# Two-layer transformer: grouped-query attention and squared-ReLU MLP with seven-product matrix multiplication

A Trainium2 kernel in Tile, and a series of changes to it. Each change is traced through the code, then its result is given.

Each layer runs attention, then `wo_phase`, then an MLP whose up and down projections replace eight half-size block products by seven. In the projections and the MLP each fp32 operand is split into a high and a low F32R part, and three matmuls per step accumulate the product in PSUM. In `mlp_up` a loop over 16 blocks of `FB` columns loads raw weights on the sync queue (block 0's are loaded and combined in `up_first`), splits and combines them in `weights`, runs the products in `tokens`, and stores seven hidden tiles per block to DRAM. The pool `ur` has three slots of tag `r`, `uq` has one slot each of `q0` and `q1`, the `uw` tiles alternate by `b % 2`, and `h` has `HB` = 11 slots. Data dependences and slot releases become semaphore waits, and `follow` also keeps the products in code order on the PE.

## The inputs

The reference program's inputs, by name, type and shape:

~~~text
x_prompt: float32 [1, 1024, 1024]
x_sample: float32 [8, 16, 1024]
cache_k_a: float32 [1, 8, 128, 4, 64]
cache_v_a: float32 [1, 8, 128, 4, 64]
cache_k_b: float32 [8, 128, 4, 64]
cache_v_b: float32 [8, 128, 4, 64]
g_attn: float32 [2, 1024]
g_mlp: float32 [2, 1024]
w_qkv_a: float32 [1, 1024, 1536]
g_q_a: float32 [1, 64]
g_k_a: float32 [1, 64]
sink_a: float32 [1, 16]
w_o_a: float32 [1, 1024, 1024]
g_kv: float32 [1024]
w_kv: float32 [1024, 512]
g_k_b: float32 [64]
w_q_b: float32 [1, 1024, 1024]
g_q_b: float32 [1, 64]
rel_bias_b: float32 [1, 16, 257]
w_o_b: float32 [1, 1024, 1024]
w_up: float32 [2, 1024, 4096]
w_down: float32 [2, 4096, 1024]
~~~

## The kernel

This version passes the check below. Parts that the changes do not touch are left out, as marked.

~~~python
from contextlib import ExitStack, nullcontext
import numpy as np
import concourse.bass as bass
import concourse.tile as tile
from concourse import mybir
F32 = mybir.dt.float32
F32R = mybir.dt.float32r
AF = mybir.ActivationFunctionType
ALU = mybir.AluOpType
AX = mybir.AxisListType
PE = mybir.EngineType.PE
P = 128
D = 1024
KC = D // P
NT = 8
ST = NT
NTILE = NT + 1
H = 16
KV = 4
G = 4
HD = 64
FF = 4096
FB = 256
NFB = FF // FB
SIDE = (0, 1, 6, 2, 3, 4, 5)
HB = 11
RORDER = (0, 1, 5, 2, 3, 6, 4)
EPS = 1e-6
BIG = 1e30
NREL = 257
SLOPES = [float(np.float32(2.0) ** np.float32(-8.0 * h / H)) for h in range(1, H + 1)]
C_BA = 0
C_SA = 256
C_SL2 = 544
C_SLS = 560
C_OH = 564
C_W = 568
def shape_constants():
# ... lines 39 to 47 left out
    for hh in range(4):
        for b in range(2):
            r = slice(b * 64 + hh * 16, b * 64 + hh * 16 + 16)
            sa[r, b * P : (b + 1) * P] = P + i[:, None] - np.arange(P)[None, :]
            sa[r, 256 + b * 16 : 256 + b * 16 + 16] = np.abs(i[:, None] - i[None, :])
# ... lines 53 to 58 left out
def halves(t):
    return [t[:, 0:4], t[:, 4:8]]
class Build:
    def __init__(self, tc, ins, outs):
        self.tc = tc
        self.nc = tc.nc
        self.ins = ins
        self.outs = outs
    def psum(self, role, shape, name):
        pool, tag = self.roles[role]
        return pool.tile(shape, F32, tag=tag, name=name)
    def psum_pools(self, st, name, banks, roles):
        pools = {}
        for tag, (bufs, _) in banks.items():
            pools[tag] = st.enter_context(
                self.tc.tile_pool(
# ... lines 75 to 77 left out
            )
        self.roles = {r: (pools[t], t) for r, t in roles.items()}
    def pool(self, st, name, bufs=1, side=None):
        return st.enter_context(
            self.tc.tile_pool(name=name, bufs=bufs, side=side, reuse_waits="tile")
        )
    def pad(self, st, name, n, side=None):
        self.pool(st, name, side=side).tile([P, n], F32, tag="pad", name="pad")
    def split(self, hi, lo, src, hi_eng="act", lo_eng="dve"):
        nc = self.nc
        if hi_eng == "act":
            a = nc.scalar.copy(hi, src)
        elif hi_eng == "pool":
            a = nc.gpsimd.tensor_copy(hi, src)
        else:
            a = nc.vector.tensor_copy(hi, src)
        e = nc.vector if lo_eng == "dve" else nc.gpsimd
        return a, e.tensor_tensor(lo, src, hi.bitcast(F32), ALU.subtract)
    def raw(self, shape):
        self.nraw += 1
        pool, tag = self.raws[self.nraw % len(self.raws)]
        return pool.tile(shape, F32, tag=tag, name=tag, bufs=2)
    def load_block(self, dst, w, n0, g, ks=range(0, KC, 2), first=False):
        nc = self.nc
        wr = w.rearrange("(k p) n -> p k n", p=P)
# ... lines 103 to 110 left out
    def load_wo(self, dst, w, half, ks):
        for k in ks:
            raw = self.raw([P, D])
            r0 = (half * 4 + k) * P
            self.nc.sync.dma_start(raw, w[r0 : r0 + P, :])
            self.split(dst[:, 0, k, :], dst[:, 1, k, :], raw, "pool" if "G" in self.engs else "act", lo_eng="pool" if "w" in self.engs else "dve")
    def eng(self, c):
        return self.nc.gpsimd if c in self.engs else self.nc.vector
    def wo_proj(self, ps, oh, ol, w, nn, ks=range(4)):
        nc = self.nc
        for k in ks:
            nc.tensor.matmul(ps, oh[:, k, :], w[:, 0, k, nn], start=(k == 0), stop=False)
            nc.tensor.matmul(ps, oh[:, k, :], w[:, 1, k, nn], start=False, stop=False)
            nc.tensor.matmul(ps, ol[:, k, :], w[:, 0, k, nn], start=False, stop=(k == 3))
    def split_g(self, hi, lo, raw, g, k0, first=False):
        nc = self.nc
        for k in range(raw.shape[1]):
# ... lines 128 to 135 left out
    def wslot(self, kc=KC, n=512):
        self.nw += 1
        return self.wa[(self.nw + 1) % 2].tile([P, 2, kc, n], F32R, tag="w", name="w")
    def stats(self, small, junk, x, t):
        nc = self.nc
        ssq = small.tile([P, 1], F32, tag="xssq", name="xssq")
        nc.scalar.activation(junk, x, AF.Square, accum_out=ssq)
        nc.vector.tensor_scalar(self.vx[:, t : t + 1], ssq, 1.0 / D, EPS, ALU.mult, ALU.add)
# ... lines 144 to 151 left out
    def proj(self, ps, ah, al, w, ks=range(KC)):
        nc = self.nc
        for k in ks:
            a, b = ah[k // 4][:, k % 4, :], al[k // 4][:, k % 4, :]
            nc.tensor.matmul(ps, a, w[:, 0, k, :], start=(k == 0), stop=False)
            nc.tensor.matmul(ps, a, w[:, 1, k, :], start=False, stop=False)
            nc.tensor.matmul(ps, b, w[:, 0, k, :], start=False, stop=(k == KC - 1))
    def q_stage1(self, work, small, ps, t, nb, fold):
# ... lines 160 to 162 left out
        qr = work.tile([P, 8, HD], F32, tag="qr", name="qr", bufs=self.qrb)
        nc.scalar.activation(qn, ps3, AF.Square)
        nc.scalar.copy(qr, ps3)
        ssq = small.tile([P, 8], F32, tag="qssq", name="qssq")
        nc.vector.tensor_reduce(ssq, qn, AX.X, ALU.add)
        ms = small.tile([P, 8], F32, tag="qms", name="qms")
# ... lines 169 to 174 left out
        rs = small.tile([P, 8], F32, tag="qrs", name="qrs")
# ... lines 176 to 178 left out
    def q_stage2(self, qpool, qr, t):
        pt = self.transpose_pairs(qr, 4)
        qT = qpool.tile([P, 2, G, P], F32R, tag="qT", name="qT", bufs=2)
# ... lines 182 to 191 left out
    def transpose_pairs(self, x, n):
        pt = self.psum("q", [P, n, P], "ps_q")
        xf = x.rearrange("p h d -> p (h d)")
        for i in range(n):
            self.nc.tensor.transpose(pt[:, i, :], xf[:, i * P : (i + 1) * P], self.ident)
        return pt
    def stack(self, src, even, odd):
        a, b = slice(0, 64), slice(64, 128)
        self.split(even[a], even[b], src[a])
        self.split(odd[b], odd[a], src[b])
    def kv_stage1(self, work, small, ps, t, gk, gq8, gkq8, vst, kout, vout):
        nc = self.nc
        ps3 = ps[:, 0:256].rearrange("p (h d) -> p h d", d=HD)
        kw = work.tile([P, 2, KV, HD], F32, tag="kw", name="kw")
# ... lines 206 to 217 left out
        ssq = small.tile([P, KV], F32, tag="kssq", name="kssq")
        nc.vector.tensor_reduce(ssq, kn, AX.X, ALU.add)
        ms = small.tile([P, KV], F32, tag="kms", name="kms")
        nc.vector.tensor_scalar(ms, ssq, self.ex[:, t : t + 1], 1.0 / HD, ALU.add, ALU.mult)
        rs = small.tile([P, KV], F32, tag="krs", name="krs")
# ... lines 223 to 230 left out
    def k_stack(self, work, kn, gq8):
        nc = self.nc
        ks = work.tile([P, KV, HD], F32, tag="ks", name="ks")
        nc.vector.tensor_tensor(ks, kn, gq8.unsqueeze(1).to_broadcast([P, KV, HD]), ALU.mult)
        return ks
# ... lines 236 to 249 left out
    def p_split(self, apool, get):
# ... lines 251 to 254 left out
        pth = apool.tile([P, G * P], F32R, tag="pth", name="pth")
        ptl = apool.tile([P, G * P], F32R, tag="ptl", name="ptl")
        self.split(pth, ptl, pt.rearrange("p h q -> p (h q)"))
        return pth, ptl
    def pv_mm(self, pv, v, pts, first, last):
        self.nc.tensor.matmul(pv, v, pts[0], start=first, stop=False)
        self.nc.tensor.matmul(pv, v, pts[1], start=False, stop=last)
# ... lines 262 to 269 left out
    def pv_store(self, apool, pv, dst, j):
        nc = self.nc
        t = apool.tile([P, 512], F32, tag="pvt", name="pvt", bufs=2)
# ... lines 273 to 278 left out
    def pv_out(self, apool, pv, oT, j):
        nc = self.nc
        t = apool.tile([64, 2, 2, P], F32, tag="pvt", name="pvt", bufs=1)
# ... lines 282 to 290 left out
    def score_a(self, apool, small, t, j, qT, probs):
        nc = self.nc
        t0 = max(0, t - 1)
        W = (t - t0 + 1) * P
        bias = self.cst[:, C_BA + 256 - W : C_BA + 256]
        mn = small.tile([P, G], F32, tag="mn", name="mn")
        l = small.tile([P, G], F32, tag="l", name="l")
        p = apool.tile([P, G, 256], F32, tag="p", name="p", bufs=self.pb)
# ... lines 299 to 325 left out
    def sink_norm(self, small, nm, sink, l, n):
        nc = self.nc
        sd = small.tile([P, G], F32, tag="sd", name="sd")[:, :n]
        nc.vector.tensor_tensor(sd, nm, sink, ALU.add)
        se = small.tile([P, G], F32, tag="se", name="se")[:, :n]
        nc.scalar.activation(se, sd, AF.Exp)
        nc.vector.tensor_tensor(l, l, se, ALU.add)
        li = small.tile([P, G], F32, tag="li", name="li")[:, :n]
        self.mark = nc.vector.reciprocal(li, l)
        return li
    def score_b(self, apool, small, t, j, qT, probs):
# ... lines 337 to 342 left out
        l = small.tile([P, G, 2], F32, tag="l", name="l")
        li = small.tile([P, G], F32, tag="li", name="li")
        def mm(out, i, sl, n):
            for v in range(2):
                nc.tensor.matmul(
                    out, qT[:, i, :], self.KT[:, sl : sl + n, j, v, :],
                    start=(v == 0), stop=(v == 1),
                )
        for i2 in range(0, G, 2):
# ... lines 352 to 363 left out
            mn = small.tile([P, 2, 2], F32, tag="mnb", name="mnb")
# ... lines 365 to 376 left out
            for i in range(2):
                h = i2 + i
                p = apool.tile([P, 640], F32, tag="p", name="p", bufs=self.pb)
# ... lines 380 to 399 left out
    def score_w(self, apool, small, t, j, qT, probs):
# ... lines 401 to 404 left out
        W = nk * P
        ps = []
        l = small.tile([P, G], F32, tag="l", name="l")
        li = small.tile([P, G], F32, tag="li", name="li")
        for i2 in range(0, G, 2):
# ... lines 410 to 416 left out
            mn = small.tile([P, 2, 2], F32, tag="mnb", name="mnb")
# ... lines 418 to 427 left out
            for i in range(2):
                h = i2 + i
                p = apool.tile([P, 640], F32, tag="p", name="p", bufs=self.pb)
# ... lines 431 to 443 left out
    def spill_sample(self, layer, nb, qTs):
        for j in range(2):
            self.nc.sync.dma_start(
                self.qT8d[layer][2 * nb + j], qTs[j].rearrange("p h q -> p (h q)").bitcast(F32)
            )
    def unit(self, up, small, layer, bp, j, v8, gq8, cache_k, cache_v):
        nc = self.nc
        kc = up.tile([P, 2, HD], F32, tag="kc", name="kc")
        nc.sync.dma_start(kc, cache_k[2 * bp : 2 * bp + 2, :, j, :].rearrange("b k d -> k b d"))
        vc = up.tile([P, 2, P], F32R, tag="vc", name="vc")
        vh, vl = vc[:, :, 0:HD], vc[:, :, HD:P]
        vr = up.tile([P, 2, HD], F32, tag="vr", name="vr")
        nc.sync.dma_start(vr, cache_v[2 * bp : 2 * bp + 2, :, j, :].rearrange("b k d -> k b d"))
        qu = up.tile([P, 2, P], F32R, tag="qu", name="qu")
# ... lines 458 to 461 left out
        kb = up.tile([P, 288], F32R, tag="kb", name="kb")
# ... lines 463 to 467 left out
        else:
            bias = up.tile([P, 288], F32, tag="ub", name="ub")
# ... lines 470 to 480 left out
        else:
            ks = up.tile([P, 2, P], F32R, tag="uks", name="uks")
# ... lines 483 to 495 left out
        mn = small.tile([P, 1], F32, tag="smn", name="smn")
        pn = up.tile([P, P], F32, tag="pn", name="pn")
        nc.gpsimd.memset(pn, 0.0)
        p = up.tile([P, 288], F32, tag="sp", name="sp") if layer == 0 else bias
        l = small.tile([P, 1], F32, tag="sl", name="sl")
# ... lines 501 to 507 left out
        else:
            nc.vector.tensor_tensor_reduce(s, s, bias, 1.0, BIG, ALU.add, ALU.min, mn)
            nc.scalar.activation(p, s, AF.Exp, bias=mn, scale=-1.0, accum_out=l)
            li = small.tile([P, 1], F32, tag="sli", name="sli")
# ... lines 512 to 520 left out
        pts = up.tile([P, 2, 2, P], F32R, tag="pts", name="pts")
# ... lines 522 to 533 left out
        t = up.tile([64, 2, P], F32, tag="uot", name="uot")
        nc.scalar.copy(t, po[64:P])
        nc.vector.tensor_tensor(t, po[0:64], t, ALU.add)
        so = up.tile([P, 2, 32], F32, tag="so", name="so")
# ... lines 538 to 544 left out
    def load_gvec(self, pool, g, tag, mul=None):
        t = pool.tile([P, HD], F32, tag=tag, name=tag)
        self.nc.sync.dma_start(t, g.partition_broadcast(P))
        if mul is not None:
            self.nc.vector.tensor_scalar(t, t, mul, None, ALU.mult)
        return t
    def x_in(self, t):
        return self.xp_in[t * P : (t + 1) * P, :] if t < NT else self.xs_in
    def norm(self, small, junk, x):
        nc = self.nc
        ssq = small.tile([P, 1], F32, tag="mssq", name="mssq")
        nc.scalar.activation(junk, x, AF.Square, accum_out=ssq)
        ms = small.tile([P, 1], F32, tag="mms", name="mms")
        nc.vector.tensor_scalar(ms, ssq, 1.0 / D, EPS, ALU.mult, ALU.add)
        rs = small.tile([P, 1], F32, tag="mrs", name="mrs")
        nc.gpsimd.tensor_tensor(rs, ms, self.mhalf[:, 0:1], ALU.pow)
        return nc.vector.scalar_tensor_tensor(x, x, rs, self.gb, ALU.mult, ALU.mult)
    def wo_phase(self, layer, sx, x8, wo):
        nc = self.nc
        with ExitStack() as st:
# ... lines 565 to 569 left out
            def O(t, z):
# ... lines 571 to 573 left out
                if len(xs) % 5 < 2:
                    xs[t] = self.rawp.tile([P, D], F32, tag="raw", name="x")
                else:
                    xs[t] = work.tile([P, D], F32, tag="x", name="x", bufs=3)
# ... lines 578 to 582 left out
            def second():
                self.last = work.tile([P, 4, P], F32, tag="o2", name="o2")
                return self.last
            def load_o(t, z):
                o = work.tile([P, 4, P], F32, tag=f"o{z}", name="o")
                self.load_halves(layer, 1, t, o, second, nc.vector)
                oh = work.tile([P, 4, P], F32R, tag=f"oh{z}", name="oh")
                ol = work.tile([P, 4, P], F32R, tag=f"ol{z}", name="ol")
                self.split(oh, ol, o)
                osp[t] = oh, ol
            def M(t):
# ... lines 594 to 601 left out
                if t not in self.kept:
                    self.norm(small, work.tile([P, D], mybir.dt.bfloat16, tag="junk", name="junk"), x)
            def turn(src, dst, c, d):
                ps = self.psum("n", [P, 4, P], "ps_n")
                for k in range(4):
                    nc.tensor.transpose(ps[:, k, :], src[:, k * P : (k + 1) * P], self.ident)
                self.split(dst[0][:, d, c], dst[1][:, d, c], ps)
            def S(i):
                x1, x2 = xs[i], xs[i + NT // 2]
                s = self.sums() if i else self.sums0
                tt = nc.gpsimd.tensor_tensor
                tt(s[0], x2[:, lo], x2[:, hi], ALU.add)
                tt(s[1], s[0], x1[:, lo], ALU.subtract)
                tt(s[2], x1[:, lo], x2[:, lo], ALU.subtract)
                tt(s[3], x1[:, hi], s[1], ALU.subtract)
                return [x1[:, lo], x1[:, hi], x2[:, hi], *s]
            def T(i, src):
                c = slice(i * P, i * P + P)
                for p in (0, 1, 2, 3, 4, 5, 6):
                    turn(src[p], sx[p], c, slice(0, 4))
            order = WO_ORDER[layer]
            ready, pend = set(), []
# ... lines 624 to 627 left out
            for n, t in enumerate(order):
# ... lines 629 to 636 left out
                if t == ST:
                    def sample():
                        for h in range(2):
                            turn(xs[ST][:, h * 512 : h * 512 + 512], x8, slice(0, P), slice(4 * h, 4 * h + 4))
                    pend.append(sample)
                elif (t + 4) % NT in ready:
                    i = t % 4
# ... lines 644 to 646 left out
    def combos(self, a11, a12, a21, a22, s):
        tt = self.nc.vector.tensor_tensor
        tt(s[0], a21, a22, ALU.add)
        tt(s[1], s[0], a11, ALU.subtract)
        tt(s[3], a12, s[1], ALU.subtract)
        tt(s[2], a11, a21, ALU.subtract)
    def mm3(self, ps, ah, al, bh, bl, first, last):
        mm = self.nc.tensor.matmul
        a = mm(ps, ah, bh, start=first, stop=False, skip_group_check=True)
        mm(ps, ah, bl, start=False, stop=False, skip_group_check=True)
        return a, mm(ps, al, bh, start=False, stop=last, skip_group_check=True)
    def behind(self, a, b):
        self.tc.add_manual_dep(b.ins, a.ins.name, AFTER, reason="order")
    def follow(self, a, b):
        if self.pe is not None:
            self.behind(self.pe, a)
        self.pe = b
    def up_pools(self, st, layer):
        sx = [None] * 8
        for p in (6, 2, 3, 5, 7, 4, 1, 0):
            pool = self.pool(st, f"h{p}_{layer}", side="right")
            shape = [P, KC, P] if p == 7 else [P, 4, NT // 2 * P]
            sx[p] = [pool.tile(shape, F32R, tag=f"sx{v}", name="sx") for v in range(2)]
        qp = self.pool(st, f"uq{layer}", side="right")
        rp = self.pool(st, f"ur{layer}", side="right")
        return sx[:7], sx[7], (qp, rp)
    def up_raw(self, layer, pools, b):
        rp = pools[1]
        wu = self.ins["w_up"][layer].rearrange("(h k p) n -> h p k n", h=2, p=P)
        raw = []
        for h in range(2):
            r = rp.tile([P, 4, FB], F32, tag="r", name="ru", bufs=3)
            self.nc.sync.dma_start(r, wu[h, :, :, b * FB : (b + 1) * FB])
            raw.append(r)
        return raw
    def up_first(self, layer, pools):
        tt = self.nc.gpsimd.tensor_tensor
        raw = self.up_raw(layer, pools, 0)
        q = [pools[0].tile([P, 4, FB], F32R, tag=f"q{v}", name="wq") for v in range(2)]
        self.split(q[0], q[1], raw[0], "act", "pool")
        both = pools[1].tile([P, 4, FB], F32, tag="r", name="rt", bufs=3)
        b11, b12 = raw[0][:, :, 0:P], raw[0][:, :, P:FB]
        b21, b22 = raw[1][:, :, 0:P], raw[1][:, :, P:FB]
        t = b11, both[:, :, 0:P], b12, both[:, :, P:FB]
        tt(t[0], b12, b11, ALU.subtract)
        tt(t[1], b22, t[0], ALU.subtract)
        tt(t[3], b21, t[1], ALU.subtract)
        tt(t[2], b22, b12, ALU.subtract)
        return raw, q, t
    def mlp_up(self, layer, sx, x8, rp, first):
        nc = self.nc
        tt = nc.vector.tensor_tensor
        with ExitStack() as st:
            self.psum_pools(
# ... lines 701 to 703 left out
            groups = [[f"t0{n}" for n in (1, 2, 0, 3)] + ["q00", "q01"], ["t11", "t12"], ["t10", "t13"], ["q10", "q11"]]
            home = {}
            for n, tags in enumerate(groups):
                wp = self.pool(st, f"uw{n}_{layer}")
                home.update((t, wp) for t in tags)
            hp = self.pool(st, f"uh{layer}")
            def weights(b):
                raw, q0, t0 = first if b == 0 else (self.up_raw(layer, rp, b), None, None)
                lo = "dve" if b else "pool"
                quad = []
                for h in range(2):
                    if h == 0 and b == 0:
                        quad.append(q0)
                        continue
                    q = [
                        take(f"q{b % 2}{v}") if h else rp[0].tile([P, 4, FB], F32R, tag=f"q{v}", name="wq")
                        for v in range(2)
                    ]
                    self.split(q[0], q[1], raw[h], lo_eng=lo)
                    quad.append(q)
                b11, b12 = raw[0][:, :, 0:P], raw[0][:, :, P:FB]
                b21, b22 = raw[1][:, :, 0:P], raw[1][:, :, P:FB]
                t = b11, b22, b12, b21
                if b:
                    tt(t[0], b12, b11, ALU.subtract)
                    tt(t[2], b22, b12, ALU.subtract)
                    tt(t[1], b22, t[0], ALU.subtract)
                    tt(t[3], b21, t[1], ALU.subtract)
                else:
                    t = t0
                ts = [None] * 4
                for n in (1, 2, 0, 3):
                    w = take(f"t{b % 2}{n}")
                    self.split(w[:, 0], w[:, 1], t[n], lo_eng=lo)
                    ts[n] = w[:, 0], w[:, 1]
                q = lambda h, n: [quad[h][v][:, :, n * P : n * P + P] for v in range(2)]
                return quad, [q(0, 0), q(1, 0), q(1, 1), ts[3], ts[0], ts[1], ts[2]]
            def act(t, src):
                a = nc.scalar.activation(t, src, AF.Relu)
                nc.scalar.activation(t, t, AF.Square)
                return a
            def sample(quad):
                s8 = self.psum("s", [P, FB], "ps_s8")
                z = []
                for h in range(2):
                    for k in range(4):
                        kk = h * 4 + k
                        z.append(self.mm3(
                            s8, x8[0][:, kk], x8[1][:, kk], quad[h][0][:, k], quad[h][1][:, k],
                            kk == 0, kk == KC - 1,
                        ))
                self.follow(z[0][0], z[-1][1])
                h8 = hp.tile([P, FB], F32, tag="h8", name="h8")
                self.marks = [act(h8, s8)]
                return h8
            def turn(b, h8):
                t8 = self.psum("t", [P, 2, P], "ps_t8")
                for h in range(2):
                    nc.tensor.transpose(t8[:, h], h8[:, h * P : h * P + P], self.ident)
                h8t = hp.tile([P, 2, 2, P], F32R, tag="h8t", name="h8t")
                self.split(h8t[:, 0], h8t[:, 1], t8)
                nc.gpsimd.dma_start(self.h8d[b], h8t.bitcast(F32))
            def tokens(blk, quad, ws, e, c, with_sample):
                w = c.stop - c.start
                v = [z[:, c] for z in e]
                def product(ps, p, first, last):
                    (wh, wl), (sh, sl) = ws[p], sx[SIDE[p]]
                    z = [
                        self.mm3(
                            ps, wh[:, k], wl[:, k], sh[:, k, c], sl[:, k, c],
                            first and k == 0, last and k == 3,
                        )
                        for k in range(4)
                    ]
                    self.follow(z[0][0], z[-1][1])
                X = self.psum("x", [P, 512], "ps_x")[:, 0:w]
                Y = self.psum("y", [P, 512], "ps_y")[:, 0:w]
                Z = self.psum("z", [P, 512], "ps_z")[:, 0:w]
                product(X, 0, True, True)
                nc.scalar.copy(v[0], X)
                product(Z, 1, True, True)
                tt(v[0], Z, v[0], ALU.add)
                act(v[0], v[0])
                product(X, 5, False, True)
                nc.scalar.copy(v[1], X)
                if with_sample:
                    h8 = sample(quad)
                product(X, 6, False, True)
                a = nc.scalar.copy(v[3], X)
                product(Y, 4, True, True)
                b = tt(v[3], Y, v[3], ALU.add)
                if with_sample:
                    self.marks += [a, b]
                act(v[3], v[3])
                product(X, 3, False, True)
                act(v[2], X)
                if with_sample:
                    turn(blk, h8)
                product(Y, 2, False, True)
                tt(v[1], Y, v[1], ALU.add)
                act(v[1], v[1])
            def wtile(tag):
                return home[tag].tile([P, 4, FB] if tag[0] == "q" else [P, 2, 4, P], F32R, tag=tag, name="w")
            new = {t: wtile(t) for tags in groups for t in tags}
            take = lambda tag: new.pop(tag) if tag in new else wtile(tag)
            self.pe = None
            for b in range(NFB):
                quad, ws = weights(b)
                e = [hp.tile([P, 512], F32, tag="h", name="hc", bufs=HB) for _ in range(4)]
                if b == 0:
                    tokens(b, quad, ws, e, slice(0, 256), False)
                    tokens(b, quad, ws, e, slice(256, 512), True)
                else:
                    tokens(b, quad, ws, e, slice(0, 512), True)
                s = [hp.tile([P, 512], F32, tag="h", name="hs", bufs=HB) for _ in range(3)]
                self.combos(*e, [s[0], s[1], e[2], s[2]])
                for p, z in enumerate((e[0], e[1], e[3], s[0], s[1], e[2], s[2])):
                    nc.gpsimd.dma_start(self.hd[b // 4][:, p, b % 4], z)
    def mlp_down(self, layer, out):
        nc = self.nc
        tt = nc.vector.tensor_tensor
        wd = self.ins["w_down"][layer].rearrange("(b h p) n -> h p b n", h=2, p=P)
        with ExitStack() as st:
# ... lines 827 to 832 left out
            def fresh(tag):
                shape, dt = kinds[tag[0]]
                return homes[tag].tile(shape, dt, tag=tag, name=tag)
            slots = {}
            def place(name, *tags, side=None):
                pool = self.pool(st, f"d{name}{layer}", side=side)
                for t in tags:
                    homes[t] = pool
                    slots[t] = fresh(t)
            def take(tag):
                return slots.pop(tag) if tag in slots else fresh(tag)
            for n, tags in enumerate((("p0",), ("w2",), ("s2",), ("r5", "r6"), ("h8",), ("s1",), ("w1",), ("s0",))):
                place(f"e{n}_", *tags, side="right")
            place("a", "w0", "r1")
            place("b", "r2")
# ... lines 848 to 851 left out
            for t in range(NT // 2, NT):
                xs[t] = xp.tile([P, D], F32, tag=f"x{t}", name="x")
            self.bias_tiles(xp)
            xp.tile([P, 504], F32, tag="pad", name="pad")
            place("g", "r0")
            yp = self.pool(st, f"dy{layer}")
            for t in (ST, 0, 1):
                xs[t] = yp.tile([P, D], F32, tag=f"x{t}", name="x")
            yp = self.pool(st, f"dz{layer}")
            for t in (2, 3):
                xs[t] = yp.tile([P, D], F32, tag=f"x{t}", name="x")
            self.pe = self.sp = None
            self.nr = 0
            def take_raw():
                self.nr += 1
                return take(f"r{RORDER[(self.nr - 1) % 7]}")
            N = [slice(0, 512), slice(512, 1024)]
            ns = NFB // 4
            count = 0
            for s in range(ns):
                b = [[None, None], [None, None]]
                svs = {}
                def load(dst, src):
                    a = nc.sync.dma_start(dst, src)
                    if s == 0:
                        if self.sp is not None:
                            self.behind(self.sp, a)
                        self.sp = a
                def load_b(h, n):
                    r = take_raw()
                    load(r, wd[h, :, s * 4 : s * 4 + 4, N[n]])
                    b[h][n] = r
                def load_s(p):
                    nonlocal count
                    z = take(f"s{count % 3}")
                    svs[p] = z, f"w{(count + (count >= 9) + (count >= 16)) % 3}"
                    count += 1
                    load(z[:, 1].bitcast(F32), self.hd[s][:, p])
                def wsplit(p, src):
                    w = take(svs[p][1])
                    self.cut = self.split(w[:, 0], w[:, 1], src)
                    return w[:, 0], w[:, 1]
                def ssplit(p):
                    z = svs[p][0]
                    self.cut = self.split(z[:, 0], z[:, 1], z[:, 1].bitcast(F32))
                    return z[:, 0], z[:, 1]
                def load_x(*ts):
                    for t in ts if s == 0 else ():
                        load(xs[t], self.xd[t])
                if layer == 0 and s == 1:
                    self.prep_bias(self.dp)
                def load_h():
                    h8 = take("h8")
                    for q in range(4):
                        load(h8[:, q].bitcast(F32), self.h8d[s * 4 + q])
                    return h8
                def early(n):
                    return self.tc.high_priority(n) if s == 0 else nullcontext()
# ... lines 910 to 923 left out
                load_x(*range(NT // 2, NT))
                def product(banks, w, sv, first, done):
                    for i in range(4):
                        c = slice(i * P, i * P + P)
# ... lines 928 to 935 left out
                        done(i)
                def sample(ps, w, h, first, last):
                    z = [
                        self.mm3(
# ... lines 940 to 945 left out
                def add(t, n, ps):
                    tt(xs[t][:, N[n]], ps, xs[t][:, N[n]], ALU.add)
                def store(t):
                    if s == ns - 1:
                        nc.sync.dma_start(out(t), xs[t])
                bank = lambda role: self.psum(role, [P, 512], f"ps_{role}")
                X = [bank("x") for _ in range(4)]
# ... lines 953 to 969 left out
                Z = [bank("y") for _ in range(4)]
# ... lines 971 to 984 left out
                Y = [bank("y") for _ in range(4)]
# ... lines 986 to 991 left out
                def third(i):
                    add(i, 1, Y[i])
                    store(i)
# ... lines 995 to 1009 left out
                def fourth(i):
                    add(i + 4, 0, X[i])
                    store(i + 4)
                product(X, w, sv, False, fourth)
    def bias_tiles(self, pool):
        self.tb = pool.tile([H, NREL], F32, tag="tb", name="tb")
        self.fr = pool.tile([H, 384], F32, tag="fr", name="fr")
        self.big = pool.tile([P, KV, 288], F32, tag="big", name="big")
    def prep_bias(self, dp):
        nc = self.nc
        with ExitStack() as st:
# ... lines 1021 to 1026 left out
            fd = dp.tile([H, 384], F32, tag="fd", name="fd")
            nc.sync.dma_start(fd, fr)
            rd = dp.tile([H, P, 384], F32, tag="rd", name="rd")
            nc.sync.dma_start(rd, fd[0:H].unsqueeze(1).to_broadcast([H, P, 384]))
            ra = rd[0:H]
            def fsrc(h, off, n, nh, hs, w):
                return bass.AP(
                    tensor=ra.tensor, offset=ra.offset + h * P * 384 + 127 + off,
                    ap=[[383, n], [hs * P * 384, nh], [1, w]],
                )
# ... lines 1037 to 1044 left out
            self.biasSd = dp.tile([KV, P, 288], F32, tag="biasSd", name="biasSd")
            nc.sync.dma_start(self.biasSd[0:KV].rearrange("j p c -> p j c"), big)
    def load_gains(self, pool):
        nc, I = self.nc, self.ins
        g = pool.tile([5 * KC, P], F32, tag="pvt", name="g", bufs=1)
# ... lines 1050 to 1054 left out
    def turn_gains(self, g):
        nc = self.nc
        ps = self.psum("m", [P, 5 * KC], "ps_g")
        nc.tensor.transpose(ps, g, self.ident[0 : 5 * KC, 0 : 5 * KC])
        nc.vector.tensor_copy(self.gcol, ps)
    def token_scales(self, t, need_r):
# ... lines 1061 to 1064 left out
        if need_r:
            nc.gpsimd.tensor_tensor(
                self.rx[:, t : t + 1], self.vx[:, t : t + 1], self.mhalf[:, 0:1], ALU.pow
            )
    def run(self):
        nc, tc = self.nc, self.tc
        I = self.ins
# ... lines 1072 to 1078 left out
        with ExitStack() as top:
            cp = self.pool(top, "const")
            self.pad(top, "edge", 104, "right")
            dp = top.enter_context(tc.tile_pool(name="dram", bufs=1, space=bass.MemoryType.DRAM))
            self.dp = dp
            def const(shape, name):
                return cp.tile(shape, F32, tag=name, name=name)
            eye = cp.tile([P, P], F32, tag="eye", name="eye")
            nc.sync.dma_start(eye, I["eye"])
            self.identr = cp.tile([P, P], F32R, tag="identr", name="identr")
# ... lines 1089 to 1097 left out
            def dram(shape, name):
                return dp.tile(shape, F32, tag=name, name=name)
            self.oTd = [
                [
                    [dram([P, 2 if t < NT and CFG[l]["o2"] else 1, 4, P], f"oTd{l}_{b}_{t}")
                     for t in range(NTILE)]
                    for b in range(2)
# ... lines 1105 to 1108 left out
            self.hTd = [dram([P, 2, KC, P], f"hTd{t}") for t in range(NTILE)]
            self.hd = [dram([P, 7, 4, 512], f"hd{n}") for n in range(NFB // 4)]
            self.h8d = [dram([P, 2, 2, P], f"h8d{n}") for n in range(NFB)]
            self.qT8d = [[dram([P, 512], f"qT8d{l}_{j}") for j in range(KV)] for l in range(2)]
            self.o2 = [c["o2"] for c in CFG]
# ... lines 1114 to 1122 left out
            for layer in range(2):
                with ExitStack() as st:
                    low = st.enter_context(ExitStack())
                    self.rawp = self.pool(low, f"raw{layer}", 2)
                    self.wa = [self.pool(low, f"wa{layer}")]
                    self.nw = 0
                    keep = self.pool(low, f"keep{layer}")
                    self.gb = keep.tile([P, D], F32, tag="gb", name="gb")
                    self.sums = lambda: [
                        keep.tile([P, 512], F32, tag=f"s{n}", name="s") for n in range(4)
# ... lines 1133 to 1135 left out
                    with ExitStack() as more:
                        self.wa.append(self.pool(more, f"wb{layer}"))
                        wo = self.attention(layer)
                    sx, x8, rp = self.up_pools(st, layer)
                    first = self.up_first(layer, rp)
                    self.wo_phase(layer, sx, x8, wo)
                    low.close()
                    self.mlp_up(layer, sx, x8, rp, first)
                self.mlp_down(layer, y if layer else lambda t: self.xd[t])
    def sinks(self, ring):
        nc, I = self.nc, self.ins
        self.cst = ring.tile([P, C_W], F32, tag="cst", name="cst")
        nc.sync.dma_start(self.cst, I["consts"])
        self.sink = ring.tile([P, H], F32, tag="sink", name="sink")
        nc.sync.dma_start(self.sink, I["sink_a"][0].partition_broadcast(P))
        self.nsink = ring.tile([P, H], F32, tag="nsink", name="nsink")
        nc.vector.tensor_scalar(self.nsink, self.sink, -1.0, None, ALU.mult)
        self.ssink = ring.tile([P, KV], F32, tag="ssink", name="ssink")
        for i in range(G):
            oh, sv = self.cst[:, C_OH + i : C_OH + i + 1], self.sink[:, i : H : G]
            if i == 0:
                nc.vector.tensor_scalar(self.ssink, sv, oh, None, ALU.mult)
            else:
                nc.vector.scalar_tensor_tensor(self.ssink, sv, oh, self.ssink, ALU.mult, ALU.add)
        self.snsink = ring.tile([P, KV], F32, tag="snsink", name="snsink")
        nc.vector.tensor_scalar(self.snsink, self.ssink, -1.0, None, ALU.mult)
    def attention(self, layer):
        nc, I = self.nc, self.ins
        A = layer == 0
# ... lines 1165 to 1179 left out
        with ExitStack() as st:
# ... lines 1181 to 1192 left out
            self.scratch = lambda s, d, n: work.tile(s, d, tag="scr", name=n, bufs=2)
# ... lines 1194 to 1196 left out
            self.nraw = 1
            self.raws = [(self.rawp, "raw")]
            if cfg["rx"]:
                self.raws += [(ring, "raw2")]
            self.qrb = cfg["qrb"]
            self.KT = kvp.tile([P, NT, KV, 2, P], F32R, tag="KT", name="KT")
            self.VS = kvp.tile([P, NT, KV, P], F32R, tag="VS", name="VS")
            v8 = kvp.tile([P, KV, P], F32R, tag="v8", name="v8")
            hts, qTs, qss, kss, probs, oTs, xr = {}, {}, {}, {}, {}, {}, {}
            x_src = self.x_in if A else lambda t: self.xd[t]
            def X(t):
                if A and t == ST:
                    xr[t] = apool.tile([P, D], F32, tag="qT", name="x", bufs=2)
                elif A:
                    xr[t] = work.tile([P, D], F32, tag="x", name="x", bufs=2)
                elif t == ST:
                    nb = cfg["bias_bufs"]
                    x = ring.tile([P, G, 256], F32, tag="biasB", name="x", bufs=nb)
                    xr[t] = x.rearrange("p g k -> p (g k)")
                else:
                    xr[t] = self.rawp.tile([P, D], F32, tag="raw", name="x")
                nc.sync.dma_start(xr[t], x_src(t))
            def N(t, at="h"):
                x = xr.pop(t)
                if at == "h":
                    hh = hpool.tile([P, 2, 4, P], F32R, tag="hh", name="hh")
                    hl = hpool.tile([P, 2, 4, P], F32R, tag="hl", name="hl")
                    hh, hl = ([z[:, 0], z[:, 1]] for z in (hh, hl))
                elif at == "p" and A:
                    hh = apool.tile([P, 2, 4, P], F32R, tag="p", name="hh", bufs=cfg["p_bufs"])
                    hl = apool.tile([P, 2, 4, P], F32R, tag="p", name="hl", bufs=cfg["p_bufs"])
                    hh, hl = ([z[:, 0], z[:, 1]] for z in (hh, hl))
                elif at == "pt":
                    hh = [apool.tile([P, 4, P], F32R, tag="pth", name="hh") for _ in range(2)]
                    hl = [apool.tile([P, 4, P], F32R, tag="ptl", name="hl") for _ in range(2)]
                else:
                    n = cfg["p_bufs"]
                    hh = [apool.tile([P, 4, P], F32R, tag="p", name="hh", bufs=n) for _ in range(2)]
                    hl = [apool.tile([P, 4, P], F32R, tag="p", name="hl", bufs=n) for _ in range(2)]
# ... lines 1236 to 1241 left out
            def spill(t):
                for z in range(2):
                    c = slice(4 * z, 4 * z + 4)
                    for v in range(2):
                        d = nc.sync.dma_start(self.hTd[t][:, v, c], hts[t][v][z].bitcast(F32))
                        if t in (0, 1, ST):
                            self.behind(self.gate, d)
            def R(t):
                hh = hpool.tile([P, 2, 4, P], F32R, tag="hh", name="hh")
                hl = hpool.tile([P, 2, 4, P], F32R, tag="hl", name="hl")
                for z, tl in enumerate((hh, hl)):
                    src = self.hTd[t][:, z].rearrange("p (a k) q -> p a k q", a=2)
                    nc.sync.dma_start(tl.bitcast(F32), src)
                hts[t] = [hh[:, 0], hh[:, 1]], [hl[:, 0], hl[:, 1]]
            def chunks(t, w, done, role):
                ps = []
                def chunk(k):
                    if k == 0:
                        ps.append(self.psum(role, [P, 512], "ps_mm"))
                    self.proj(ps[0], *hts[t], w(), [k])
                    if k == KC - 1:
                        done(ps[0])
                return [lambda k=k: chunk(k) for k in range(KC)]
            def K1(t, role="m"):
                def done(ps):
                    ko, vo = self.kv_out[layer].get(t, (None, None))
                    vst = self.VS[:, t] if t < NT else v8
                    kss[t] = self.kv_stage1(work, small, ps, t, gk, gq8, gkq8, vst, ko, vo)
                return chunks(t, lambda: wkv, done, role)
            def K2(t):
                if t < NT:
                    self.k_transpose(kss.pop(t), [self.KT[:, t, :, v] for v in range(2)])
                else:
                    kt8 = self.rawp.tile([P, KV, P], F32R, tag="raw", name="kt8")
                    self.k_transpose(kss.pop(t), [kt8])
                    nc.sync.dma_start(self.kT8d[layer], kt8.bitcast(F32))
            def Q1(t, nb, role="m"):
                def done(ps):
                    qss[t] = self.q_stage1(work, small, ps, t, nb, A)
                return chunks(t, lambda: wq[nb], done, role)
            def Q2(t, nb):
                r = self.q_stage2(apool, qss.pop(t), t)
                if t == ST:
                    self.spill_sample(layer, nb, r)
                else:
                    qTs[t, 2 * nb], qTs[t, 2 * nb + 1] = r
# ... lines 1288 to 1307 left out
            def O(g, pv):
# ... lines 1309 to 1312 left out
                if j % 2 == 0:
                    oTs[t] = work.tile([P, 4, P], F32, tag="oT", name="oT")
# ... lines 1315 to 1323 left out
                def fill(i):
                    i, m = (i - 1, n) if n >= cfg["lead"] else (i, n + 1)
                    for f in fills[max(0, len(fills) * i // m) : max(0, len(fills) * (i + 1) // m)]:
                        f()
# ... lines 1328 to 1344 left out
            def U(n):
                j, bp = n // 4, n % 4
                return self.unit(up, small, layer, bp, j, v8, gq8, ck, cv)
            def second():
                self.last = self.scratch([P, 4, P], F32, "o2")
                return self.last
            def WO(t, half):
# ... lines 1352 to 1354 left out
                if kind == 0:
                    oh = work.tile([P, 4, P], F32R, tag="ks", name="oh")
                    ol = work.tile([P, 4, P], F32R, tag="kw", name="ol")
                elif kind == 1:
                    oh = work.tile([P, 4, P], F32R, tag="qr", name="oh", bufs=self.qrb)
                    ol = work.tile([P, 4, P], F32R, tag="qr", name="ol", bufs=self.qrb)
                else:
                    oh = hpool.tile([P, 4, P], F32R, tag="hh", name="oh")
                    ol = hpool.tile([P, 4, P], F32R, tag="hl", name="ol")
                self.split(oh, ol, o, "pool" if "O" in self.engs else "act", "pool" if "o" in self.engs else "dve")
                home = cfg["xt"].get(("AB"[half], t))
                if home == "x":
                    xt = work.tile([P, D], F32, tag="x", name="xo", bufs=2)
                elif home in ("hh", "hl"):
                    xt = hpool.tile([P, D], F32, tag=home, name="xo")
                else:
                    xt = self.rawp.tile([P, D], F32, tag="raw", name="xo")
# ... lines 1372 to 1387 left out
            def bias_b(j):
                b = ring.tile([P, G, 256], F32, tag="biasB", name="biasB", bufs=cfg["bias_bufs"])
                nc.sync.dma_start(b, self.fsrc(j * G, 0, P, G, 1, 256))
                nc.vector.memset(b[0:64, :, 192:256], BIG)
                self.biasB[j] = b
# ... lines 1393 to 1429 left out
            gkq8 = ring.tile([P, HD], F32, tag="gkq", name="gkq")
# ... lines 1431 to 1440 left out
            def run(fs):
                for f in fs:
                    f()
            def weave(*fs):
                for z in zip(*fs):
                    run(z)
# ... lines 1447 to 1487 left out
            def prefetch(g):
                for c, t in plan.get(g, ()):
                    if c in "AB":
                        pre[c, t] = WO(t, "AB".index(c))
# ... lines 1492 to 1500 left out
            def NX(t):
                N(t)
                if t + 1 < NT:
                    X(t + 1)
            def loads(g):
                for n, at in enumerate(cfg["ld"]):
                    for i in range(4):
                        if at[i] == g:
                            load(n, i)
# ... lines 1510 to 1584 left out
TAIL = [
# ... lines 1586 to 1603 left out
WO_PRIO = 600
AFTER = mybir.DependencyInfo(mybir.DependencyClass.NoSync, mybir.DependencyReason.DATA)
EARLY = (300, 150, 110, 90)
WO_ORDER = [[0, 4, 1, 5, 2, 6, 3, 7, ST], [0, 4, 1, 5, 6, 2, 7, 3, ST]]
CFG = [
# ... lines 1609 to 1613 left out
TC_KW = dict(schedule_with_timeline_sim=True)
_INS = [
# ... lines 1616 to 1619 left out
_OUTS = [
# ... lines 1621 to 1631 left out
def kernel(**inputs):
# ... lines 1633 to 1639 left out
    for name, a in given.items():
        arrays[f"in_{name}"] = a
        ins[name] = nc.dram_tensor(
# ... lines 1643 to 1645 left out
    for i, (shape, dtype) in enumerate(_OUTS):
        dt = mybir.dt.from_np(np.dtype(dtype))
        outs.append(nc.dram_tensor(f"out_{i}", shape, dt, kind="ExternalOutput").ap())
# ... lines 1649 to 1653 left out
~~~

## The check

Each version is built for the chip and then run in the instruction-level simulator with its race detector on. The run must end, and the outputs must be finite and agree with the reference within bounds. A version can fail by a data race (a PSUM bank conflict among them), a semaphore race, a deadlock, NaN or inf, wrong values, a read of memory that it has not written, or a refusal by the build. The simulator fills memory that was never written with NaN and refuses most reads of bytes that still belong to an earlier tile. Tile gives a tile its slot at its first write; tiles of one tag take their slots in the order in which the code first writes them, while other ready work may be reordered; a deadlock over slots is found when the kernel is built.

## Change 1, to the kernel above

~~~diff
--- before.py
+++ after.py
@@ -24,6 +24,7 @@
 NFB = FF // FB
 SIDE = (0, 1, 6, 2, 3, 4, 5)
 HB = 11
+EARLY_BLOCKS = 2
 RORDER = (0, 1, 5, 2, 3, 6, 4)
 EPS = 1e-6
 BIG = 1e30
@@ -707,6 +708,7 @@
                 wp = self.pool(st, f"uw{n}_{layer}")
                 home.update((t, wp) for t in tags)
             hp = self.pool(st, f"uh{layer}")
+            qe = self.pool(st, f"ue{layer}", side="right")
             def weights(b):
                 raw, q0, t0 = first if b == 0 else (self.up_raw(layer, rp, b), None, None)
                 lo = "dve" if b else "pool"
@@ -716,7 +718,7 @@
                         quad.append(q0)
                         continue
                     q = [
-                        take(f"q{b % 2}{v}") if h else rp[0].tile([P, 4, FB], F32R, tag=f"q{v}", name="wq")
+                        take(f"q{b % 2}{v}") if h else (qe if b == 1 else rp[0]).tile([P, 4, FB], F32R, tag=f"q{v}", name="wq")
                         for v in range(2)
                     ]
                     self.split(q[0], q[1], raw[h], lo_eng=lo)
@@ -724,17 +726,14 @@
                 b11, b12 = raw[0][:, :, 0:P], raw[0][:, :, P:FB]
                 b21, b22 = raw[1][:, :, 0:P], raw[1][:, :, P:FB]
                 t = b11, b22, b12, b21
-                if b:
-                    tt(t[0], b12, b11, ALU.subtract)
-                    tt(t[2], b22, b12, ALU.subtract)
-                    tt(t[1], b22, t[0], ALU.subtract)
-                    tt(t[3], b21, t[1], ALU.subtract)
-                else:
-                    t = t0
+                tt(t[0], b12, b11, ALU.subtract)
+                tt(t[2], b22, b12, ALU.subtract)
+                tt(t[1], b22, t[0], ALU.subtract)
+                tt(t[3], b21, t[1], ALU.subtract)
                 ts = [None] * 4
                 for n in (1, 2, 0, 3):
                     w = take(f"t{b % 2}{n}")
-                    self.split(w[:, 0], w[:, 1], t[n], lo_eng=lo)
+                    self.split(w[:, 0], w[:, 1], t[n])
                     ts[n] = w[:, 0], w[:, 1]
                 q = lambda h, n: [quad[h][v][:, :, n * P : n * P + P] for v in range(2)]
                 return quad, [q(0, 0), q(1, 0), q(1, 1), ts[3], ts[0], ts[1], ts[2]]
@@ -807,18 +806,28 @@
             new = {t: wtile(t) for tags in groups for t in tags}
             take = lambda tag: new.pop(tag) if tag in new else wtile(tag)
             self.pe = None
-            for b in range(NFB):
-                quad, ws = weights(b)
-                e = [hp.tile([P, 512], F32, tag="h", name="hc", bufs=HB) for _ in range(4)]
-                if b == 0:
-                    tokens(b, quad, ws, e, slice(0, 256), False)
-                    tokens(b, quad, ws, e, slice(256, 512), True)
-                else:
-                    tokens(b, quad, ws, e, slice(0, 512), True)
-                s = [hp.tile([P, 512], F32, tag="h", name="hs", bufs=HB) for _ in range(3)]
+            halves = [slice(0, 256), slice(256, 512)]
+            def htile(name):
+                return hp.tile([P, 512], F32, tag="h", name=name, bufs=HB)
+            def finish(b, e):
+                s = [htile("hs") for _ in range(3)]
                 self.combos(*e, [s[0], s[1], e[2], s[2]])
                 for p, z in enumerate((e[0], e[1], e[3], s[0], s[1], e[2], s[2])):
                     nc.gpsimd.dma_start(self.hd[b // 4][:, p, b % 4], z)
+            begun = []
+            for b in range(EARLY_BLOCKS):
+                quad, ws = weights(b)
+                e = [htile("hc") for _ in range(4)]
+                tokens(b, quad, ws, e, halves[0], False)
+                begun.append((b, quad, ws, e))
+            for b, quad, ws, e in begun:
+                tokens(b, quad, ws, e, halves[1], True)
+                finish(b, e)
+            for b in range(EARLY_BLOCKS, NFB):
+                quad, ws = weights(b)
+                e = [htile("hc") for _ in range(4)]
+                tokens(b, quad, ws, e, slice(0, 512), True)
+                finish(b, e)
     def mlp_down(self, layer, out):
         nc = self.nc
         tt = nc.vector.tensor_tensor
~~~

The change runs the first token half of `EARLY_BLOCKS` blocks before their second halves, puts block 1's first `q` pair in a new pool `qe`, and computes block 0's combinations in `weights` instead of taking `t0`. Two things are to be checked: whether `raw[0]` still holds the loaded weights when `weights(0)` subtracts, and whether both begun blocks' tiles get slots without a circular wait.

`up_first` works in place. Its `t` is `b11, both[:, :, 0:P], b12, both[:, :, P:FB]`, and `b11` and `b12` are the two column halves of `raw[0]`. GPSIMD leaves b12 − b11 in the first half and b22 − b12 in the second, and `first` hands this same `raw` to `weights(0)`.

There `tt(t[0], b12, b11, ALU.subtract)` now runs for block 0 too. It forms (b22 − b12) − (b12 − b11) where b12 − b11 belongs. `tt(t[2], b22, b12, ALU.subtract)` gives b22 − (b22 − b12) = b12, and `t[1]` and `t[3]` inherit the wrong `t[0]`. Every access is ordered, so there is no race. `quad` stays right, since `q0` was split before the subtractions.

The `h` slots number 4 + 4 + 3 = 11 = `HB`. Block 1 has its own `qe` pair and `b % 2` tags, and `up_first` and the splits of `weights(0)` free the `r` slots, so no wait closes a circle. Four of block 0's seven products, `ts[3], ts[0], ts[1], ts[2]`, multiply wrong weights into the prompt tokens.

Verdict: it gives wrong values.

Result: the version gave wrong values.

~~~text
output 0 (1, 1024, 1024): relative error 9.194e-01 (under 2e-2 is asked for); farthest at (0, 389, 969): 9.3115873336792 for -1.8046995401382446
output 1 (8, 16, 1024): relative error 2.068e-06 (under 2e-2 is asked for); farthest at (7, 1, 784): 1.7067606449127197 for 1.7067852020263672
output 2 (1, 1, 128, 4, 64): relative error 4.467e-07 (under 2e-2 is asked for); farthest at (0, 0, 58, 1, 12): -2.8925559520721436 for -2.892559051513672
output 3 (1, 1, 128, 4, 64): relative error 4.934e-07 (under 2e-2 is asked for); farthest at (0, 0, 102, 1, 16): 3.4338486194610596 for 3.4338455200195312
output 4 (1, 512, 4, 64): relative error 6.033e-01 (under 2e-2 is asked for); farthest at (0, 110, 1, 13): -3.1988484859466553 for -0.027339715510606766
[cut]
~~~

## Change 2, to the kernel above

~~~diff
--- before.py
+++ after.py
@@ -24,6 +24,7 @@
 NFB = FF // FB
 SIDE = (0, 1, 6, 2, 3, 4, 5)
 HB = 11
+EARLY_BLOCKS = 2
 RORDER = (0, 1, 5, 2, 3, 6, 4)
 EPS = 1e-6
 BIG = 1e30
@@ -679,21 +680,7 @@
             self.nc.sync.dma_start(r, wu[h, :, :, b * FB : (b + 1) * FB])
             raw.append(r)
         return raw
-    def up_first(self, layer, pools):
-        tt = self.nc.gpsimd.tensor_tensor
-        raw = self.up_raw(layer, pools, 0)
-        q = [pools[0].tile([P, 4, FB], F32R, tag=f"q{v}", name="wq") for v in range(2)]
-        self.split(q[0], q[1], raw[0], "act", "pool")
-        both = pools[1].tile([P, 4, FB], F32, tag="r", name="rt", bufs=3)
-        b11, b12 = raw[0][:, :, 0:P], raw[0][:, :, P:FB]
-        b21, b22 = raw[1][:, :, 0:P], raw[1][:, :, P:FB]
-        t = b11, both[:, :, 0:P], b12, both[:, :, P:FB]
-        tt(t[0], b12, b11, ALU.subtract)
-        tt(t[1], b22, t[0], ALU.subtract)
-        tt(t[3], b21, t[1], ALU.subtract)
-        tt(t[2], b22, b12, ALU.subtract)
-        return raw, q, t
-    def mlp_up(self, layer, sx, x8, rp, first):
+    def mlp_up(self, layer, sx, x8, rp, raw0):
         nc = self.nc
         tt = nc.vector.tensor_tensor
         with ExitStack() as st:
@@ -708,33 +695,26 @@
                 home.update((t, wp) for t in tags)
             hp = self.pool(st, f"uh{layer}")
             def weights(b):
-                raw, q0, t0 = first if b == 0 else (self.up_raw(layer, rp, b), None, None)
-                lo = "dve" if b else "pool"
+                raw = self.up_raw(layer, rp, b) if b else raw0
                 quad = []
                 for h in range(2):
-                    if h == 0 and b == 0:
-                        quad.append(q0)
-                        continue
                     q = [
                         take(f"q{b % 2}{v}") if h else rp[0].tile([P, 4, FB], F32R, tag=f"q{v}", name="wq")
                         for v in range(2)
                     ]
-                    self.split(q[0], q[1], raw[h], lo_eng=lo)
+                    self.split(q[0], q[1], raw[h])
                     quad.append(q)
                 b11, b12 = raw[0][:, :, 0:P], raw[0][:, :, P:FB]
                 b21, b22 = raw[1][:, :, 0:P], raw[1][:, :, P:FB]
                 t = b11, b22, b12, b21
-                if b:
-                    tt(t[0], b12, b11, ALU.subtract)
-                    tt(t[2], b22, b12, ALU.subtract)
-                    tt(t[1], b22, t[0], ALU.subtract)
-                    tt(t[3], b21, t[1], ALU.subtract)
-                else:
-                    t = t0
+                tt(t[0], b12, b11, ALU.subtract)
+                tt(t[2], b22, b12, ALU.subtract)
+                tt(t[1], b22, t[0], ALU.subtract)
+                tt(t[3], b21, t[1], ALU.subtract)
                 ts = [None] * 4
                 for n in (1, 2, 0, 3):
                     w = take(f"t{b % 2}{n}")
-                    self.split(w[:, 0], w[:, 1], t[n], lo_eng=lo)
+                    self.split(w[:, 0], w[:, 1], t[n])
                     ts[n] = w[:, 0], w[:, 1]
                 q = lambda h, n: [quad[h][v][:, :, n * P : n * P + P] for v in range(2)]
                 return quad, [q(0, 0), q(1, 0), q(1, 1), ts[3], ts[0], ts[1], ts[2]]
@@ -1137,10 +1117,10 @@
                         self.wa.append(self.pool(more, f"wb{layer}"))
                         wo = self.attention(layer)
                     sx, x8, rp = self.up_pools(st, layer)
-                    first = self.up_first(layer, rp)
+                    raw0 = self.up_raw(layer, rp, 0)
                     self.wo_phase(layer, sx, x8, wo)
                     low.close()
-                    self.mlp_up(layer, sx, x8, rp, first)
+                    self.mlp_up(layer, sx, x8, rp, raw0)
                 self.mlp_down(layer, y if layer else lambda t: self.xd[t])
     def sinks(self, ring):
         nc, I = self.nc, self.ins
~~~

The change removes `up_first`, loads block 0's raw weights with `up_raw` before `wo_phase`, and lets `weights` split and combine them on the path of the other blocks. Two things are to be checked: whether `raw0` reaches `weights(0)` loaded and unmodified, and whether the in-place subtractions read each quarter of `raw` before it is overwritten and after `quad` is split from it.

`up_raw` writes two `ru` tiles of tag `r`, which has three slots, before `wo_phase` is traced. Their pool `ur{layer}` is opened on `st`, so `low.close()` leaves it open. Block 1's first raw tile takes the third slot, and its second waits until `weights(0)` has read `raw0[0]`. The in-place GPSIMD subtractions went away with `up_first`, so `weights(0)` reads `raw0` as loaded, behind the DMA's completion.

The loop over `h` splits `raw[0]` and `raw[1]` into `quad` first. The subtractions overwrite what ScalarE and VectorE read there, so they wait for both. `t` is `b11, b22, b12, b21`: `t[0]` replaces b11 from b12 and b11, then `t[2]` replaces b12 from b22 and b12. Next `t[1]` replaces b22 from b22 and `t[0]`, and `t[3]` replaces b21 from b21 and `t[1]`. Each quarter has its last original read in the instruction that overwrites it. The Trainium skill's VectorE page asks for a semaphore on a same-engine read-after-write, and the tracked dependence supplies it. The four results equal those of `up_first`.

Verdict: it passes the check.

Result: the version passed the check.

## Change 3, on top of change 2

~~~diff
--- before.py
+++ after.py
@@ -694,6 +694,7 @@
                 wp = self.pool(st, f"uw{n}_{layer}")
                 home.update((t, wp) for t in tags)
             hp = self.pool(st, f"uh{layer}")
+            qe = self.pool(st, f"ue{layer}", side="right")
             def weights(b):
                 raw = self.up_raw(layer, rp, b) if b else raw0
                 quad = []
@@ -787,18 +788,28 @@
             new = {t: wtile(t) for tags in groups for t in tags}
             take = lambda tag: new.pop(tag) if tag in new else wtile(tag)
             self.pe = None
-            for b in range(NFB):
-                quad, ws = weights(b)
-                e = [hp.tile([P, 512], F32, tag="h", name="hc", bufs=HB) for _ in range(4)]
-                if b == 0:
-                    tokens(b, quad, ws, e, slice(0, 256), False)
-                    tokens(b, quad, ws, e, slice(256, 512), True)
-                else:
-                    tokens(b, quad, ws, e, slice(0, 512), True)
-                s = [hp.tile([P, 512], F32, tag="h", name="hs", bufs=HB) for _ in range(3)]
+            halves = [slice(0, 256), slice(256, 512)]
+            def htile(name):
+                return hp.tile([P, 512], F32, tag="h", name=name, bufs=HB)
+            def finish(b, e):
+                s = [htile("hs") for _ in range(3)]
                 self.combos(*e, [s[0], s[1], e[2], s[2]])
                 for p, z in enumerate((e[0], e[1], e[3], s[0], s[1], e[2], s[2])):
                     nc.gpsimd.dma_start(self.hd[b // 4][:, p, b % 4], z)
+            begun = []
+            for b in range(EARLY_BLOCKS):
+                quad, ws = weights(b)
+                e = [htile("hc") for _ in range(4)]
+                tokens(b, quad, ws, e, halves[0], False)
+                begun.append((b, quad, ws, e))
+            for b, quad, ws, e in begun:
+                tokens(b, quad, ws, e, halves[1], True)
+                finish(b, e)
+            for b in range(EARLY_BLOCKS, NFB):
+                quad, ws = weights(b)
+                e = [htile("hc") for _ in range(4)]
+                tokens(b, quad, ws, e, slice(0, 512), True)
+                finish(b, e)
     def mlp_down(self, layer, out):
         nc = self.nc
         tt = nc.vector.tensor_tensor
~~~

The change runs the first token half of blocks 0 and 1 before either second half, and opens a right-side pool `qe` in `mlp_up`. Two things are to be checked: whether the `h` slots counted by `HB` cover both blocks' `e` and the tiles of `finish`, and whether block 1's `q0` and `q1` in `rp[0]` can get slots before block 0's second half has run.

`tokens` first writes four `hc` tiles for block 0 and four for block 1, and `finish(0)` adds three `hs`: 4 + 4 + 3 = 11 = `HB`. The three `hs` of `finish(1)` take slots that block 0's seven stores release. The tag `h` therefore closes no circle.

The `q` line still reads `rp[0].tile([P, 4, FB], F32R, tag=f"q{v}", name="wq")` for `h == 0`, and `qe` gets no tile. The pool `uq{layer}` keeps the default `bufs=1`, so block 0's `q0` holds the only slot until its last reader. `ws[0]` is `q(0, 0)`, a view of that tile. `product(X, 0, True, True)` and `sample(quad)` read it in `tokens` with `halves[1]`.

That half is traced after block 1's `halves[0]`, and `follow` puts each product behind the one before. ScalarE's copy into block 1's `q0` waits for the slot. Block 1's first product waits for that copy, block 0's second half waits for block 1's products, and the slot waits for block 0's second half. Two live tiles share one slot, and nothing can move.

Verdict: it deadlocks.

Result: the version deadlocked.

~~~text
DeadlockException: Deadlock detected!
Tile wq_5966 (needed by I-5968, InstTensorCopy from kernel.py::90) is waiting for a slot of tag 'q0' of pool 'uq0' (bufs=1); all of that tag's slots are held by wq_5839.
Tile r0_9574 (needed by I-9575, InstDMACopy from kernel.py::866) is waiting for a slot of tag 'r0' (without tag= or offset=, a tile's tag is its name) of pool 'dg0' (bufs=1); all of that tag's slots are held by r0_9028.
Tile ru_6391 (needed by I-6392, InstDMACopy from kernel.py::680) is waiting for a slot of tag 'r' of pool 'ur0' (bufs=3); all of that tag's slots are held by ru_5962, ru_5964, ru_6389.
If the tiles on a line above must be live at the same time, raise bufs= for their tag or give some of them another tag.
  line 1640, in kernel: with tile.TileContext(nc, **TC_KW) as tc:
~~~
